# A change to a kernel

A Trainium2 kernel in raw Bass for eight cores. Each change is traced through the code before it is run; then its result is given, and at the end why.

## The inputs

From the reference program:

~~~python
D_MODEL = 1024
BATCH = 8
SEQ = 2048
DEPTH = 1
DEC_BATCH = 128
DEC_SEQ = 8
PAST_LEN = 16384
PAGE_SIZE = 128
D_MIX = D_MODEL
D_REC = D_MIX // 2
D_CONV = D_MIX - D_REC
H_REC = 4
DK = D_REC // H_REC
DV = D_REC // H_REC
CONV_W = 3
D_FF = 4 * D_MODEL
CHUNK = 64
N_MOD = 6
N_IN = 4 * D_REC + 3 * D_CONV
SPLITS = (D_REC, 2 * D_REC, 3 * D_REC, 4 * D_REC,
          4 * D_REC + D_CONV, 4 * D_REC + 2 * D_CONV)
EPS = 1e-6
kernel_name = "hymba_hgrn2_shortconv_adaln_step"
def setup_inputs(seed: int = 0) -> dict:
    key = jax.random.key(seed)
    ks = jax.random.split(key, 16)
    f32 = jnp.float32
    nrm = lambda k, shp, s: jax.random.normal(k, shp, f32) * s
    return {
        "x_prompt": nrm(ks[0], (BATCH, SEQ, D_MODEL), 1.0),
        "x_sample": nrm(ks[1], (DEC_BATCH, DEC_SEQ, D_MODEL), 1.0),
        "state_rec": nrm(ks[2], (DEPTH, DEC_BATCH, H_REC, DK, DV), 1.0),
        "state_conv": nrm(ks[3], (DEPTH, DEC_BATCH, CONV_W - 1, D_CONV), 1.0),
        "c_prompt": nrm(ks[4], (BATCH, D_MODEL), 1.0),
        "c_sample": nrm(ks[5], (DEC_BATCH, D_MODEL), 1.0),
        "lower_bounds": nrm(ks[6], (DEPTH + 1, D_REC), 0.1),
        "w_ada": nrm(ks[7], (DEPTH, D_MODEL, N_MOD * D_MODEL), 0.5 * D_MODEL ** -0.5),
        "b_ada": nrm(ks[8], (DEPTH, N_MOD * D_MODEL), 0.02),
        "w_in": nrm(ks[9], (DEPTH, D_MODEL, N_IN), D_MODEL ** -0.5),
        "w_conv": nrm(ks[10], (DEPTH, CONV_W, D_CONV), CONV_W ** -0.5),
        "g_onorm": 1.0 + nrm(ks[11], (DEPTH, D_REC), 0.02),
        "w_out": nrm(ks[12], (DEPTH, D_MIX, D_MODEL), D_MIX ** -0.5),
        "w_up": nrm(ks[13], (DEPTH, D_MODEL, D_FF), D_MODEL ** -0.5),
        "w_down": nrm(ks[14], (DEPTH, D_FF, D_MODEL), D_FF ** -0.5),
        "g_final": 1.0 + nrm(ks[15], (D_MODEL,), 0.02),
    }
~~~

## The kernel

This version passes the check below. Parts that the changes do not touch are left out, as marked.

~~~python
import heapq
import math
from contextlib import ExitStack
import numpy as np
import concourse.bass as bass
import concourse.mybir as mybir
from concourse.ap import AP
from concourse.bass_utils import run_bass_kernel_spmd
F32 = mybir.dt.float32
BF16 = mybir.dt.bfloat16
ALU = mybir.AluOpType
AF = mybir.ActivationFunctionType
EPS = 1e-6
NCORES = 8
CR8, NCF = 4, 20
CI, CM64, CM8, NCD, CO, CS64, CS8, NCB_ = 0, 128, 256, 384, 384, 512, 1024, 1536
ENGS = ["pe", "act", "dve", "pool", "sp"]
class Buf:
    __slots__ = ("name", "w", "r", "rng", "group", "ov", "dram")
    def __init__(self, name, rng=None, group=None):
        self.name = name
        self.w = None
        self.r = []
        self.rng = rng
        self.group = group
        self.ov = None
class Op:
    __slots__ = ("eng", "fn", "chan", "chn", "cost", "dma", "prio", "idx", "preds", "succ", "nleft", "est", "end",
                 "signal", "cnt", "snap", "wn", "vbs", "__dict__")
class Prog:
    DMA_BW = 330.0
    HW_SHARE = 0.15
    SWDGE_DEPTH = 6
    LAT = {"pe": 200.0, "act": 180.0, "dve": 180.0, "pool": 200.0, "sp": 60.0}
    PE_SLACK = 300.0
    DMA_SLACK = 4000.0
    BANKS = ["B%d" % i for i in range(8)]
    CAPS = {"G": (2, 4), "M": (1, 2), "N": (0, 1), "U": (2, 3), "O": (1, 2), "D": (0, 1), "P": (0, 2), "X": (0, 8)}
    FIFO = "PXU"
    def __init__(self, nc):
        self.nc = nc
        self.ops = []
        self.bufs = {}
        self.chans = {}
        self.base = 0
        self.swdge = []
        self.tenants = []
        self.vb_of = {}
    def bank(self, cls):
        k = len(self.tenants)
        name = "%s~%d" % (cls, k)
        self.bufs[name] = Buf(name)
        self.tenants.append((cls, name))
        self.vb_of[name] = k
        return k, name
    def buf(self, name, rng=None, group=None):
        assert name not in self.bufs, name
        x = self.bufs[name] = Buf(name, rng, group)
        return x
    def b(self, name):
        x = self.bufs.get(name)
        if x is None:
            x = self.bufs[name] = Buf(name)
        return x
    def overlaps(self, x):
        if x.ov is None:
            x.ov = []
            if x.rng is not None:
                for y in self.bufs.values():
                    if y is not x and y.rng is not None and y.rng[0] < x.rng[1] and x.rng[0] < y.rng[1]:
                        if x.group is None or x.group != y.group:
                            x.ov.append(y)
        return x.ov
    def op(self, eng, fn, r=(), w=(), cost=100.0, dma=None, prio=None):
        o = Op()
        o.eng, o.fn, o.cost, o.dma = eng, fn, cost, dma
# ... lines 77 to 81 left out
        preds = {}
        def add(d, raw):
            if d is None or d is o:
                return
            preds[d.idx] = preds.get(d.idx, False) or raw
# ... lines 87 to 95 left out
        o.wn = w[0] if w else "-"
# ... lines 97 to 115 left out
    def schedule(self):
        ops = self.ops
# ... lines 118 to 127 left out
        queue = {"pool": [], "sp": [], "act": []}
# ... lines 129 to 137 left out
        count = {c: 0 for c in self.CAPS}
# ... lines 139 to 141 left out
        def room(o):
            for v in o.vbs:
                if home[v] is None:
                    c = self.tenants[v][0]
                    if c in self.FIFO and v != turn[c][len(turn[c]) - 1]:
                        return False
                    spare = len(idle) - sum(max(0, min(lo - count[k], len(turn[k]))) for k, (lo, hi) in self.CAPS.items() if k != c)
                    if count[c] >= self.CAPS[c][1] or (spare <= 0 if count[c] >= self.CAPS[c][0] else not idle):
                        return False
            return True
        def settle(o):
            for v in o.vbs:
                if home[v] is None:
                    home[v] = idle.pop(0)
                    turn[self.tenants[v][0]].remove(v)
                    count[self.tenants[v][0]] += 1
                    for d in members[last_in[home[v]]] if home[v] in last_in else ():
                        follow.append((o.idx, d.idx))
                    last_in[home[v]] = v
        S = {"seq": 0, "tq": 0.0, "win": 0, "wbusy": 0.0, "cold": True}
        def push(t, kind, o):
            S["seq"] += 1
            heapq.heappush(ev, (t, S["seq"], kind, o))
        def rates():
            hw = [k for k in ("sp", "act") if queue[k]]
            if queue["pool"]:
                r = {k: self.HW_SHARE / len(hw) for k in hw}
                r["pool"] = 1.0 - (self.HW_SHARE if hw else 0.0)
                return r
            return {k: 1.0 / len(hw) for k in hw}
        def next_fluid():
            r = rates()
            return S["tq"] + min(queue[k][0][1] / v for k, v in r.items()) if r else None
# ... lines 175 to 188 left out
        def pe_cost(st, c):
            def roll(to):
                while (S["win"] + 1) * 3413.0 <= to:
                    S["cold"] = S["wbusy"] < 0.5 * 3413.0
                    S["wbusy"] = 0.0
                    S["win"] += 1
# ... lines 195 to 203 left out
            return t - st
        def start(e, now):
            if busy[e]:
                return
# ... lines 208 to 225 left out
            order[e].append(o)
            c = o.cost if o.dma is None else {"pool": 600.0, "sp": 400.0, "act": 80.0}[e]
            if e == "pe":
                c = pe_cost(now, c)
            busy[e] = True
            push(now + c, "free", o)
        def finish(o, now):
            for v in o.vbs:
                left[v] -= 1
                if left[v] == 0:
                    push(now + self.LAT[o.eng] + self.PE_SLACK, "bank", v)
            for q in succ[o.idx]:
                if o.dma is not None:
                    x = now + (0.0 if q.eng == "sp" else self.DMA_SLACK)
                elif q.eng == o.eng:
                    x = now + (60.0 if q.eng != "pe" else 0.0)
                else:
                    x = now + self.LAT[o.eng] + (self.PE_SLACK if q.eng == "pe" else 0.0)
                q.est = max(q.est, x)
                q.nleft -= 1
                if q.nleft == 0:
                    heapq.heappush(late[q.eng], (q.est, q.idx, q))
                    push(max(q.est, now), "ready", q)
        for o in ops:
            if o.nleft == 0:
                heapq.heappush(late[o.eng], (0.0, o.idx, o))
# ... lines 252 to 254 left out
        while True:
            nf = next_fluid()
            if not ev and nf is None:
                break
            if not ev or (nf is not None and nf < ev[0][0]):
                advance(nf + 1e-9)
                continue
# ... lines 262 to 285 left out
    def ordered(self, plan):
        for i, d in plan[2]:
            self.ops[i].preds.append((self.ops[d], False))
        return {e: [self.ops[i] for i in plan[1][e]] for e in ENGS}
    def emit(self, plan):
# ... lines 291 to 345 left out
        with ExitStack() as es:
            esem = {e: es.enter_context(nc.semaphore("sem_" + e)) for e in ["pe", "act", "dve", "pool"]}
            csem = {}
            for i, c in enumerate(self.chans):
                csem[c] = es.enter_context(nc.semaphore("ch%d" % i))
# ... lines 351 to 373 left out
            def _(t):
                run("pe", t)
            @block.scalar
            def _(t):
                run("act", t)
            @block.vector
            def _(t):
                run("dve", t)
            @block.gpsimd
            def _(t):
                run("pool", t)
            @block.sync
            def _(t):
                run("sp", t)
def nfree(ap):
    n = 1
    for d in ap.shape[1:]:
        n *= d
    return n
def build_program():
    return assemble(assemble(None))
def assemble(plan):
    nc = bass.Bass("TRN2", target_bir_lowering=False)
    def din(name, shape):
        return nc.dram_tensor(name, shape, F32, kind="ExternalInput").ap()
    def dout(name, shape):
        return nc.dram_tensor(name, shape, F32, kind="ExternalOutput").ap()
    xp_d = din("xp", [2048, 1024]); xs_d = din("xs", [128, 1024])
    srec_d = din("srec", [16, 128, 512]); scv_d = din("sconvT", [128, 128]); vec_d = din("vecs", [128, 72])
    cc_d = din("ccT", [128, 136]); bg_d = din("b_gate", [2048]); bg4_d = din("b_gate4", [4, 512])
    wada_d = din("w_ada", [12, 128, 4096]); win_d = din("w_in", [7, 128, 4096]); wout_d = din("w_out", [2, 128, 4096])
    wup_d = din("w_up", [8, 128, 4096]); wdn_d = din("w_down", [8, 128, 4096])
    gfin_d = din("g_final", [1024]); cF_d = din("constF", [128, NCF]); cB_d = din("constB", [128, NCD])
    yp_d = dout("yp", [2048, 1024]); ys_d = dout("ys", [128, 1024]); recp_d = dout("recp", [128, 512])
    convp_d = dout("convp", [128, 4, 2]); recs_d = dout("recs", [16, 128, 512]); convs_d = dout("convs", [128, 4, 32])
    wscr_d = nc.dram_tensor("wscr", [16, 128, 4096], BF16, kind="Internal").ap()
    x1_d = nc.dram_tensor("x1", [17, 128, 1024], F32, kind="Internal").ap()
    gate_d = nc.dram_tensor("gates", [17, 2048], F32, kind="Internal").ap()
    P = Prog(nc)
    es = ExitStack()
    es.enter_context(nc.allow_non_contiguous_dma(reason="small one-time strided vector loads / state rows"))
    def mm(specs, r, w, prio=None):
        specs = list(specs)
        def fn(e):
            ins = None
            for (o_, l_, r_, st, sp_) in specs:
                ins = e.matmul(o_, lhsT=l_, rhs=r_, start=st, stop=sp_, skip_group_check=True)
            return ins
        c = sum(max(nfree(s[2]) * 0.4167 + 2.5, 25.0) for s in specs)
        return P.op("pe", fn, r, w, c, prio=prio)
    def tr(specs, r, w, prio=None):
        specs = list(specs)
        def fn(e):
            ins = None
            for (o_, i_, id_) in specs:
                ins = e.transpose(out=o_, in_=i_, identity=id_)
            return ins
        return P.op("pe", fn, r, w, 56.0 * len(specs), prio=prio)
    def act(out, in_, func, r, w, scale=None, bias=None, accum=None, prio=None):
        kw = {}
        c = 70.0 + nfree(in_) * 0.84
        if scale is not None:
            kw["scale"] = scale
            c += 0 if isinstance(scale, float) else 93
        if bias is not None:
            kw["bias"] = bias
            c += 0 if isinstance(bias, float) else 93
        if accum is not None:
            kw["accum_out"] = accum
            c += 93
        return P.op("act", lambda e: e.activation(out=out, in_=in_, func=func, **kw), r, w, c, prio=prio)
    def vec_cost(eng, ap, mode):
        n = nfree(ap)
        return (75.0 + n * 1.042 / mode) if eng == "dve" else (100.0 + n * 2.3)
    def tt(eng, out, in0, in1, op, r, w, prio=None, mode=1.0):
        return P.op(eng, lambda e: e.tensor_tensor(out=out, in0=in0, in1=in1, op=op), r, w, vec_cost(eng, out, mode), prio=prio)
    def ts(eng, out, in0, s1, s2, op0, op1, r, w, prio=None, mode=2.0):
        if op1 is None:
            f = lambda e: e.tensor_scalar(out=out, in0=in0, scalar1=s1, scalar2=None, op0=op0)
        else:
            f = lambda e: e.tensor_scalar(out=out, in0=in0, scalar1=s1, scalar2=s2, op0=op0, op1=op1)
        return P.op(eng, f, r, w, vec_cost(eng, out, mode), prio=prio)
    def stt(out, in0, scalar, in1, op0, op1, r, w, prio=None):
        return P.op("dve", lambda e: e.scalar_tensor_tensor(out=out, in0=in0, scalar=scalar, in1=in1, op0=op0, op1=op1),
                    r, w, vec_cost("dve", out, 1.0) + 45.0, prio=prio)
    def scan(out, d0, d1, r, w, prio=None):
        return P.op("dve", lambda e: e.tensor_tensor_scan(out=out, data0=d0, data1=d1, initial=0.0, op0=ALU.mult, op1=ALU.add),
                    r, w, vec_cost("dve", out, 0.5), prio=prio)
    def copy(eng, out, in_, r, w, prio=None):
        if eng == "act":
            return act(out, in_, AF.Copy, r, w, prio=prio)
        return P.op(eng, lambda e: e.tensor_copy(out=out, in_=in_), r, w, vec_cost(eng, out, 1.0), prio=prio)
    def memset(eng, ap, val, w):
        return P.op(eng, lambda e: e.memset(ap, val), [], w, 200.0)
    def dma(eng, out, in_, r, w, nbytes, prio=None, after=()):
        c = {"pool": 1000.0, "sp": 600.0, "act": 100.0}[eng]
        o = P.op(eng, lambda e: e.dma_start(out=out, in_=in_), r, w, c, dma=float(nbytes), prio=prio)
        o.preds += [(d, True) for d in after]
        return o
    UPORD = (1, 2, 0, 3, 5, 6, 4, 7)
    at = {"p": 0}
    top = {"m": 0}
    def place(name, shape, dt=F32, offset=None):
        n = 1
        for d in shape[1:]:
            n *= d
        size = n * (4 if dt == F32 else 2)
        size = (size + 31) // 32 * 32
        if offset is None:
            offset = at["p"]
            at["p"] += size
        t = nc.alloc_sbuf_tensor_at(name, shape, dt, offset=SB0 + offset)
        return t, (offset, offset + size)
    def one(name, shape, dt=F32, offset=None):
        t, rg = place(name, shape, dt, offset)
        P.buf(name, rg)
        return t
    SB0 = (nc.sbuf_base + 63) // 64 * 64
    SBN = nc.sbuf_usable_end - SB0
    class Ring:
        def __init__(self, name, n, shape, dt=F32, offset=None):
            self.t, self.names, self.i = [], [], 0
            for k in range(n):
                t, rg = place("%s%d" % (name, k), shape, dt, offset)
                if offset is not None:
                    offset = rg[1]
                P.buf("%s%d" % (name, k), rg)
                self.t.append(t)
                self.names.append("%s%d" % (name, k))
            self.end = rg[1]
        def take(self):
            k = self.i % len(self.t)
            self.i += 1
            return self.t[k], self.names[k]
# ... lines 508 to 512 left out
    for j in range(2):
        t, rg = place("wout%d" % j, [128, 8, 512], BF16)
        P.buf("wout%d" % j, rg); wout.append(t); wout_n.append("wout%d" % j)
    wup, wup_n = [], []
    for j in range(8):
        t, rg = place("wup%d" % j, [128, 8, 512], BF16, offset=j * 8192)
        P.buf("wup%d" % j, rg); wup.append(t); wup_n.append("wup%d" % j)
    a0 = at["p"]
    hT = [one("hT%d" % i, [128, 8, 256], BF16) for i in range(2)]
    hT.append(one("hT2", [128, 8, 256], BF16, offset=8 * 8192))
    qdR = Ring("qd", 4, [128, 512], BF16)
    nkR = Ring("nk", 4, [128, 512], BF16)
    k0 = at["p"]
    ktR = Ring("kt", 3, [128, 512], BF16)
    vtR = Ring("vt", 4, [128, 512], BF16)
    sgR = Ring("sg", 4, [128, 512])
    mix = []
    def mix_slot(i, offset=None):
        t, rg = place("mix%d" % i, [128, 8, 256], BF16, offset)
        for j in range(8):
            P.buf("mix%d_%d" % (i, j), (rg[0] + j * 512, rg[0] + (j + 1) * 512))
        mix.append(t)
    mix_slot(0); mix_slot(1)
    TsR = Ring("Ts", 1, [128, 512]); SdR = Ring("Sd", 1, [128, 512])
    SbR = Ring("Sb", 2, [128, 512], BF16)
    smR = Ring("sm", 2, [128, 512], BF16)
    sqR = Ring("sq", 2, [128, 512], BF16)
    ubR = Ring("ub", 2, [128, 2, 260])
    bgr = one("bgr", [128, 512], BF16, offset=at["p"])
    ucar = one("ucar", [128, 4, 32]); uco = one("uco", [128, 4, 32])
    ucR = Ring("uc", 2, [128, 4, 2])
    decR = Ring("dec", 3, [128, 4, 4]); decS = Ring("decs", 1, [128, 4, 16])
    shl = one("shl", [128, 8, 2], BF16); cfe = one("cfe", [128, 8]); ecf = one("ecf", [128, 4])
    lbv = one("lbv", [128, 4]); oml = one("oml", [128, 4]); lnoml = one("lnoml", [128, 4])
    vecT = one("vecT", [128, 72]); scT = one("scT", [128, 8, 17], BF16)
    at["p"] = max(at["p"], a0 + 7 * 8192)
    ada0R = Ring("adaf", 4, [128, 8, 512], BF16, offset=k0)
    uT, _ = place("uT", [128, 32, 384], BF16, offset=a0)
    for i, fc in enumerate([4 * b + i for b in UPORD for i in range(4)]):
        P.buf("uT%d" % fc, (a0 + i * 768, a0 + (i + 1) * 768))
    upos = {fc: i for i, fc in enumerate([4 * b + i for b in UPORD for i in range(4)])}
    u0 = at["p"]
    at["p"] += 24576
    adaR = Ring("ada", 2, [128, 8, 512], BF16, offset=u0)
    WX = Ring("WX", 4, [128, 512], F32, offset=u0 + 16384)
# ... lines 558 to 562 left out
    kmR = Ring("km", 2, [128, 512], BF16, offset=SlR.end)
    wdn, wdn_n = [], []
    for j, off in enumerate((u0, u0 + 8192, u0 + 16384, a0 - 8192, a0 + 24576, a0 + 32768, a0 + 40960, a0 + 49152)):
        t, rg = place("wdn%d" % j, [128, 8, 512], BF16, offset=off)
        P.buf("wdn%d" % j, rg); wdn.append(t); wdn_n.append("wdn%d" % j)
    w0 = at["p"]
    WR = Ring("W", 9, [128, 512])
    class View(Ring):
        def __init__(self, items):
            self.t, self.names, self.i = [x[0] for x in items], [x[1] for x in items], 0
    wall = list(zip(WR.t, WR.names)) + list(zip(WX.t, WX.names))
    NBR = View(wall[0:2]); WT = View(wall[2:5]); WF = View(wall[5:9]); ER = View(wall[9:13])
    h2T, _ = place("h2T", [128, 8, 384], BF16, offset=w0 + 6 * 2048)
    for s in range(3):
        P.buf("h2T%d" % s, (w0 + 6 * 2048, w0 + 9 * 2048), group="h2T")
    xnR = Ring("xn", 2, [128, 1024])
    xrR = Ring("xr", 3, [128, 1024])
    xG = at["p"]
    Gp = one("Gp", [128, 1024]); Gs = one("Gs", [128, 1024])
    xeR = Ring("xe", 2, [128, 1024], F32, offset=xG)
    SbF = (one("rout", [128, 512], F32, offset=xG + 4096), "rout")
    sg2R = Ring("sx", 2, [128, 512], F32, offset=xG + 4096)
    A2R = Ring("A2_", 2, [128, 512], F32, offset=at["p"])
    vt2R = Ring("vx", 2, [128, 512], BF16, offset=at["p"] + 2048)
    mix_slot(2, at["p"])
    cin = one("cin", [128, 8, 17], F32, offset=at["p"]); ctmp = one("ctmp", [128, 8, 17], F32, offset=at["p"] + 544)
    gfin_b = one("gfin_b", [128, 1024])
    modT = one("modT", [128, 32, 17])
    cF = one("cF", [128, NCF]); selb = one("selb", [128, 2], BF16); cB = one("cB", [128, NCB_], BF16)
    stR = Ring("st", 8, [128, 1])
    assert at["p"] <= SBN
    ident = cB[:, CI:CI + 128]; onesb = cB[:, CO:CO + 128]
    badaT = vecT[:, 0:48]; lbT = vecT[:, 48:56].rearrange("p (r h) -> p r h", h=4)
    wcT = vecT[:, 56:68].rearrange("p (j c) -> p j c", c=4); gon = vecT[:, 68:72]
    PSB = {n_: nc.alloc_psum_tensor(n_, [128, 512], F32) for n_ in Prog.BANKS}
    class Banks:
        def __init__(self, cls):
            self.cls = cls
        def take(self):
            k, n = P.bank(self.cls)
            return PSB[plan[0][k] if plan else "B0"], n
    GA, MR, NR, UR, OR, DR, PR, GB = (Banks(c) for c in "GMNUODPX")
    MB2 = 1024 * 512 * 4
    ada_slot = {}
    flat = lambda t: t[:].rearrange("p k n -> p (k n)")
    def load_ada(j):
        t, n = (ada0R if j < 4 else adaR).take()
        ada_slot[j] = (t, n)
        dma("pool", flat(t), wada_d[j], [], [n], MB2)
    def load_in(j):
        dma("pool", flat(win[j]), win_d[j], [], [win_n[j]], MB2)
    def load_out(j):
        dma("pool", flat(wout[j]), wout_d[j], [], [wout_n[j]], MB2)
    def convert(i, after):
        dma("pool", wscr_d[i], wup_d[i] if i < 8 else wdn_d[i - 8], [], ["wscr%d" % i], 1.5 * MB2, after=after)
    up_ops = {}
    def load_up(j):
        up_ops[j] = dma("sp", flat(wup[j]), wscr_d[j], ["wscr%d" % j], [wup_n[j]], MB2 / 2)
    def load_dn(j):
        gate = up_ops.get(4 if j == 2 else 7)
        dma("pool", flat(wdn[j]), wdn_d[j], [], [wdn_n[j]], MB2, after=[gate] if gate else ())
    P.buf("cBm", P.bufs["cB"].rng, "cB")
    dma("sp", cin[:].rearrange("p k n -> p (k n)"), cc_d[:, :], [], ["cin"], 128 * 544)
    dma("pool", cB[:, 0:NCD], cB_d[:, :], [], ["cB"], 128 * 4 * NCD)
    dma("sp", cF[:], cF_d[:, :], [], ["cF"], 128 * 4 * NCF)
    dma("sp", vecT[:], vec_d[:, :], [], ["vecT"], 128 * 288)
    memset("pool", cB[:, CO:CO + 128], 1.0, ["cBm"])
    for c0, n in ((CS64, 64), (CS8, 8)):
        memset("pool", cB[:, c0:c0 + 512], 1.0, ["cBm"])
        memset("pool", cB[:, c0:c0 + 512].rearrange("p (c t) -> p c t", t=n)[:, :, 0:1], 0.0, ["cBm"])
# ... lines 633 to 640 left out
    act(lbv[:], oml[:], AF.Exp, ["oml"], ["lbv"], scale=-1.0)
    ts("dve", oml[:], lbv[:], -1.0, 1.0, ALU.mult, ALU.add, ["lbv"], ["oml"])
    ts("dve", gon, gon, math.sqrt(128.0), None, ALU.mult, None, ["vecT"], ["vecT"])
    mod_bank = {}
    def mod_block(bi, first, j0, out_j0):
        if first:
            mod_bank[0] = DR.take()
        bank, bn = mod_bank[0]
        t, n = ada_slot[bi]
        c0 = 0 if first else 68
        for cj in range(4):
            col = c0 + cj * 17
            mm([(bank[:, col:col + 17], t[:, k, cj * 128:(cj + 1) * 128], scT[:, k, :], k == 0, k == 7) for k in range(8)],
               [n, "scT"], [bn])
        if not first:
            tt("dve", modT[:, out_j0:out_j0 + 8, :], bank[:, 0:136].rearrange("p (a b) -> p a b", b=17),
               badaT[:, j0:j0 + 8].unsqueeze(2).to_broadcast([128, 8, 17]), ALU.add, [bn, "vecT"], ["modT%d" % (out_j0 // 8)])
            if out_j0 in (8, 24):
                ts("dve", modT[:, out_j0:out_j0 + 8, :], modT[:, out_j0:out_j0 + 8, :], 1.0, None, ALU.add, None, ["modT%d" % (out_j0 // 8)], ["modT%d" % (out_j0 // 8)])
    def gate_half(bi, g, half, gt, gt_n):
        t, n = ada_slot[bi]
        bank, bn = DR.take()
        mm([(bank[0:17, :], scT[:, k, :], t[:, k, :], k == 0, k == 7) for k in range(8)], [n, "scT"], [bn])
        c0 = half * 512
        tt("dve", gt[0:17, c0:c0 + 512], bank[0:17, :], gt[0:17, c0:c0 + 512], ALU.add, [bn, gt_n], [gt_n])
    def gates(g, after=()):
        gt, gt_n = xrR.take()
        src = bg_d[g * 1024:(g + 1) * 1024]
        dma("sp", gt[0:17, :], src.partition_broadcast(17), [], [gt_n], 17 * 4096, after=after)
        for half in range(2):
            gate_half((4 if g == 0 else 10) + half, g, half, gt, gt_n)
        dma("sp", gate_d[:, g * 1024:(g + 1) * 1024], gt[0:17, :], [gt_n], ["gated%d" % g], 17 * 4096)
# ... lines 673 to 689 left out
    def bias_rows():
        (b_, bn), (c_, cn) = WT.take(), WT.take()
        dma("sp", b_[0:4, :], bg4_d[:, :], [], [bn], 4 * 2048)
        copy("dve", selb[0:4, :], cF[0:4, 2:4], ["cF"], ["selb"])
        copy("dve", bgr[0:4, :], b_[0:4, :], [bn], ["bgr"])
        tt("dve", c_[0:4, :], b_[0:4, :], bgr[0:4, :], ALU.subtract, [bn, "bgr"], [cn])
        ts("dve", b_[0:4, :], bgr[0:4, :], cF[0:4, 0:1], None, ALU.mult, None, ["bgr", "cF", cn], [bn])
        stt(bgr[0:4, :], c_[0:4, :], cF[0:4, 1:2], b_[0:4, :], ALU.mult, ALU.add, [cn, bn, "cF"], ["bgr"])
    def load_gates(g, sample=True, prompt=True):
        gd = gate_d[:, g * 1024:(g + 1) * 1024]
        if prompt:
            dma("sp", Gp[:], gd[0:1, :].to_broadcast([128, 1024]), ["gated%d" % g], ["Gp"], 128 * 4096)
        if sample:
            dma("sp", Gs[:], AP(gate_d.tensor, 2048 + g * 1024, [[2048, 16], [0, 8], [1, 1024]]), ["gated%d" % g], ["Gs"], 128 * 4096)
    def rstd(src, src_n, junk, junk_n):
        s_, sn = stR.take()
        act(junk, src, AF.Square, [src_n], [junk_n, sn], accum=s_[:])
        act(s_[:], s_[:], AF.Ln, [sn], [sn], scale=1.0 / 1024, bias=EPS)
        act(s_[:], s_[:], AF.Exp, [sn], [sn], scale=-0.5)
        return s_, sn
    def fetch(src_d, rdeps, ring=None, eng="act"):
        x, xn = (ring or xnR).take()
        dma(eng, x[:], src_d, rdeps, [xn], 128 * 4096)
        return x, xn
    def normed(src_d, rdeps, buf=None):
        x, xn = buf or fetch(src_d, rdeps)
        nb, nbn = NBR.take()
        nbv = nb[:].bitcast(BF16)
        s_, sn = rstd(x[:], xn, nbv, nbn)
        ts("dve", nbv, x[:], s_[:], None, ALU.mult, None, [xn, sn], [nbn])
        return nbv, nbn
    def sample_mod(nbv, nbn, dst, dst_n, c0, j_sh, j_sc):
        M, Mn = NR.take()
        Mb = M[:, :].bitcast(BF16)
        tr([(Mb[:, j * 128:(j + 1) * 128], nbv[:, j * 128:(j + 1) * 128], ident) for j in range(8)], [nbn, "cB"], [Mn])
        for jh in range(2):
            W, Wn = WT.take()
            trv = Mb[:, jh * 512:(jh + 1) * 512].rearrange("p (j s t) -> p j s t", s=16, t=8)
            tmv = W[:].rearrange("p (j s t) -> p j s t", s=16, t=8)
            hv = dst[:, jh * 4:(jh + 1) * 4, c0:c0 + 128].rearrange("p j (s t) -> p j s t", t=8)
            scb = AP(modT, (j_sc + 4 * jh) * 17 + 1, [[544, 128], [17, 4], [1, 16], [0, 8]])
            shb = AP(modT, (j_sh + 4 * jh) * 17 + 1, [[544, 128], [17, 4], [1, 16], [0, 8]])
            tt("dve", tmv, trv, scb, ALU.mult, [Mn, "modT%d" % (j_sc // 8)], [Wn])
            tt("dve", hv, tmv, shb, ALU.add, [Wn, "modT%d" % (j_sh // 8)], [dst_n])
    def norm1(kind, ti, eng="act"):
        hi = (0, 2, 1)[hcnt[0]] if hcnt[0] < 3 else (hcnt[0] + 1) % 2
        h, hn = hT[hi], "hT%d" % hi
        hcnt[0] += 1
        if kind == "s":
            nbv, nbn = normed(xs_d[:, :], [])
            sample_mod(nbv, nbn, h, hn, 0, 0, 8)
            return h, hn
        nbs = [normed(None, None, fetch(xp_d[(ti * 2 + b) * 128:(ti * 2 + b + 1) * 128, :], [], None, eng)) for b in range(2)]
        for jh in range(2):
            M, Mn = NR.take()
            Mb = M[:, :].bitcast(BF16)
            for b in range(2):
                tr([(Mb[:, j * 256 + b * 128:j * 256 + (b + 1) * 128], nbs[b][0][:, (jh * 4 + j) * 128:(jh * 4 + j + 1) * 128], ident)
                    for j in range(4)], [nbs[b][1], "cB"], [Mn])
            for j in range(4):
                jj = jh * 4 + j
                ts("dve", h[:, jj, :], Mb[:, j * 256:(j + 1) * 256], modT[:, 8 + jj, 0:1], modT[:, jj, 0:1], ALU.mult, ALU.add,
                   [Mn, "modT0", "modT1"], [hn], mode=1.0)
        return h, hn
    hcnt = [0]
    xs_first = {}
    def norm_first(ti):
        hi = (0, 2, 1)[ti]
        hcnt[0] += 1
        nbs = [normed(None, None, x) for x in xs_first[ti]]
        for jh in range(2):
            M, Mn = NR.take()
            Mb = M[:, :].bitcast(BF16)
            for b in range(2):
                tr([(Mb[:, j * 256 + b * 128:j * 256 + (b + 1) * 128], nbs[b][0][:, (jh * 4 + j) * 128:(jh * 4 + j + 1) * 128], ident)
                    for j in range(4)], [nbs[b][1], "cB"], [Mn])
            copy("act" if jh else "dve", nT[ti][:, jh * 4:(jh + 1) * 4, :], Mb[:, :].rearrange("p (j t) -> p j t", t=256), [Mn], ["nT%d" % ti])
        return hT[hi], "hT%d" % hi
    def load_first(ti):
        xs_first[ti] = [fetch(xp_d[(ti * 2 + b) * 128:(ti * 2 + b + 1) * 128, :], [], xeR if ti == 1 else None, "pool") for b in range(2)]
    def mod_first(ti, shift):
        h, hn = hs[ti]
        for jj in range(8):
            if shift:
                ts("dve", h[:, jj, :], nT[ti][:, jj, :], modT[:, 8 + jj, 0:1], modT[:, jj, 0:1], ALU.mult, ALU.add,
                   ["nT%d" % ti, "modT0", "modT1"], [hn], mode=4.0)
            else:
                ts("dve", h[:, jj, :], nT[ti][:, jj, :], modT[:, 8 + jj, 0:1], None, ALU.mult, None, ["nT%d" % ti, "modT1"], [hn], mode=4.0)
    def shift_first():
        v = modT[:, 0:8, 0:1]
        copy("dve", shl[:, :, 0:1], v, ["modT0"], ["shl"])
        tt("dve", shl[:, :, 1:2], v, shl[:, :, 0:1], ALU.subtract, ["modT0", "shl"], ["shl"])
        bank, bn = DR.take()
        for hd in range(4):
            mm([(bank[:, hd * 2:hd * 2 + 2], win[1][:, k, hd * 128:(hd + 1) * 128], shl[:, k, :], k == 0, k == 7) for k in range(8)],
               [win_n[1], "shl"], [bn])
        copy("dve", cfe[:], bank[:, 0:8], [bn], ["cfe"])
        c3 = cfe[:].rearrange("p (h a) -> p h a", a=2)
        tt("dve", c3[:, :, 0:1], c3[:, :, 0:1], c3[:, :, 1:2], ALU.add, ["cfe"], ["cfe"])
        act(ecf[:], c3[:, :, 0:1].rearrange("p h a -> p (h a)"), AF.Exp, ["cfe"], ["ecf"], scale=-1.0)
    state = {"T": None, "dec": None, "uc": None, "mixi": 0}
    def proj(h, hn, blk, heads, TT):
        bank, bn = GA.take()
        for i, hd in enumerate(heads):
            mm([(bank[:, i * TT:(i + 1) * TT], win[blk][:, k, hd * 128:(hd + 1) * 128], h[:, k, 0:TT], k == 0, k == 7) for k in range(8)],
               [win_n[blk], hn], [bn])
        return bank, bn
    def mixer_tile(kind, ti, last, h, hn, xblk, mark=()):
        TT = 256 if kind == "p" else 128
        NB = TT // 128
        C = 64 if kind == "p" else 8
        NCH = TT // C
        NCB = 128 // C
        NH = 512 // TT
# ... lines 804 to 856 left out
        def hv(d, hd, a, b):
            g, i = hd // NH, hd % NH
            return d[g][0][:, i * TT + a:i * TT + b]
        def dn(d):
            return [d[g][1] for g in range(len(groups))]
# ... lines 862 to 877 left out
        mx = mix[mi]
        mxn = ["mix%d_%d" % (mi, j) for j in range(8)]
        for b in range(NB):
# ... lines 881 to 896 left out
            def inter(ci, sb, sbn):
                mm([(O[:, hd * 128 + ci * C:hd * 128 + (ci + 1) * C], sb[:, hd * 128:(hd + 1) * 128],
                     hv(qd, hd, t0 + ci * C, t0 + (ci + 1) * C), False, ci == NCB - 1) for hd in range(4)], [sbn] + dn(qd), [On])
            def bdec(dt_, c):
                return dt_[:, :, c:c + 1].to_broadcast([128, 4, 128])
# ... lines 902 to 920 left out
            else:
                for ci in range(NCB):
                    S, Sn = SlR.take()
                    dma("sp", S[:], srec_d[ci], [], [Sn], 262144)
                    Sb, sbn = SbR.take()
                    copy("act", Sb[:], S[:], [Sn], [sbn])
                    inter(ci, Sb, sbn)
                    km, kmn = kmR.take()
                    ts("dve", km[:], k_[:], cF[:, CR8 + ci:CR8 + ci + 1], None, ALU.mult, None, [kn, "cF"], [kmn], mode=1.0)
                    U, Un = UR.take()
                    mm([(U[:, hd * 128:(hd + 1) * 128], km[:, hd * 128:(hd + 1) * 128], v_[:, hd * 128:(hd + 1) * 128], True, True)
                        for hd in range(4)], [kmn, vn], [Un])
                    tt("dve", S[:], S[:], U[:, :], ALU.subtract, [Sn, Un], [Sn])
                    tt("pool", v3(S), v3(S), bdec(dec, ci), ALU.mult, [Sn, dec_n], [Sn])
                    dma("sp", recs_d[ci], S[:], [Sn], ["recs%d" % ci], 262144)
            sq, sqn = sqR.take()
            act(sq[:], O[:, :], AF.Square, [On], [sqn])
            M, Mn = MR.take()
            mm([(M[:, :], onesb, sq[:], True, True)], [sqn, "cB"], [Mn])
            R_, rn = WT.take()
            act(R_[:], M[:, :], AF.Ln, [Mn], [rn], bias=128.0 * EPS)
            act(R_[:], R_[:], AF.Exp, [rn], [rn], scale=-0.5)
            tt("dve", R_[:], O[:, :], R_[:], ALU.mult, [On, rn], [rn])
            for g, heads in enumerate(groups):
                h0 = heads[0]
                tt("pool", mx[:, h0:h0 + NH, t0:t0 + 128], R_[:, h0 * 128:(h0 + NH) * 128].rearrange("p (h t) -> p h t", t=128),
                   sg[g][0][:].rearrange("p (h t) -> p h t", t=TT)[:, :, t0:t0 + 128], ALU.mult, [rn, sg[g][1]], [mxn[hd] for hd in heads])
        yield "R"
        if kind == "p":
            uc, ucn = ucR.take()
        css, ys = [], []
        for g, ccs in enumerate(groups):
            bC, nC = proj(h, hn, 5, ccs, TT)
            cs, csn = ER.take()
            copy("act", cs[:], bC[:, :], [nC], [csn])
            css.append((cs, csn))
        yield "C"
        for g, ccs in enumerate(groups):
            cs, csn = css[g]
            bH, nH = proj(h, hn, 6, ccs, TT)
# ... lines 961 to 1002 left out
        yield "B"
        if last or kind == "s":
            dma("sp", convp_d[:, :, :] if kind == "p" else convs_d[:, :, :], uco[:, :, 0:2] if kind == "p" else uco[:], ["uco"], ["convo" + kind], 65536)
        if last:
            Tp, tpn, dp, dpn, cp = state["T"]
            y, yn = SbF
            tt("pool", y[:].rearrange("p (h v) -> p h v", v=128), Tp[:].rearrange("p (h v) -> p h v", v=128),
               dp[:, :, cp:cp + 1].to_broadcast([128, 4, 128]), ALU.mult, [tpn, dpn], [yn])
            dma("sp", recp_d[:, :], y[:], [yn], ["recp"], 262144)
        G, gn = (Gp, "Gp") if kind == "p" else (Gs, "Gs")
        for b in range(NB):
            xr, xrn = xrR.take()
            src = xp_d[(ti * 2 + b) * 128:(ti * 2 + b + 1) * 128, :] if kind == "p" else xs_d[:, :]
            dma("sp", xr[:], src, [], [xrn], 128 * 4096, after=mark)
            for dh in range(2):
                bank, bn = PR.take()
                mm([(bank[:, :], mx[:, j, b * 128:(b + 1) * 128], wout[dh][:, j, :], j == 0, j == 7) for j in range(8)], mxn + [wout_n[dh], gn], [bn])
                W, Wn = WT.take()
                sl = slice(dh * 512, (dh + 1) * 512)
                tt("dve", W[:], bank[:, :], G[:, sl], ALU.mult, [bn, gn], [Wn])
                tt("pool", xr[:, sl], xr[:, sl], W[:], ALU.add, [xrn, Wn], [xrn])
            dma("sp", x1_d[xblk + b], xr[:], [xrn], ["x1_%d" % (xblk + b)], 128 * 4096)
    def norm2(blocks):
        for s, blk in enumerate(blocks):
            nbv, nbn = normed(x1_d[blk], ["x1_%d" % blk])
            if blk == SAMPLE:
                sample_mod(nbv, nbn, h2T, "h2T%d" % s, s * 128, 16, 24)
                continue
            M, Mn = NR.take()
            Mb = M[:, :].bitcast(BF16)
            tr([(Mb[:, j * 128:(j + 1) * 128], nbv[:, j * 128:(j + 1) * 128], ident) for j in range(8)], [nbn, "cB"], [Mn])
            for j in range(8):
                ts("dve", h2T[:, j, s * 128:(s + 1) * 128], Mb[:, j * 128:(j + 1) * 128], modT[:, 24 + j, 0:1], modT[:, 16 + j, 0:1],
                   ALU.mult, ALU.add, [Mn, "modT2", "modT3"], ["h2T%d" % s], mode=1.0)
    def up(blocks):
        N = 128 * len(blocks)
        for fc in [4 * b + i for b in UPORD for i in range(4)]:
            bank, bn = GB.take()
            mm([(bank[:, 0:N], wup[fc // 4][:, k, (fc % 4) * 128:(fc % 4 + 1) * 128], h2T[:, k, 0:N], k == 0, k == 7) for k in range(8)],
               [wup_n[fc // 4]] + ["h2T%d" % s for s in range(len(blocks))], [bn])
            W, Wn = WB.take()
            act(W[:, 0:N], bank[:, 0:N], AF.Relu, [bn], [Wn])
            tt("dve", uT[:, upos[fc], 0:N], W[:, 0:N], bank[:, 0:N], ALU.mult, [Wn, bn], ["uT%d" % fc])
    def down(blocks, first):
        banks = {}
        xr = {}
        for s, blk in enumerate(blocks):
            xr[s] = xrR.take()
            dma("sp", xr[s][0][:], x1_d[blk], ["x1_%d" % blk], [xr[s][1]], 128 * 4096)
        def part(s, dh, a):
            bank, bn = banks[(s, dh)]
            mm([(bank[:, :], uT[:, upos[a * 8 + k], s * 128:(s + 1) * 128], wdn[dh * 4 + a][:, k, :], a == 0 and k == 0, a == 3 and k == 7)
                for k in range(8)], ["uT%d" % (a * 8 + k) for k in range(8)] + [wdn_n[dh * 4 + a]], [bn])
        def evac(s, dh):
            bank, bn = banks[(s, dh)]
            G, gn = (Gs, "Gs") if blocks[s] == SAMPLE else (Gp, "Gp")
            W, Wn = WB.take()
            sl = slice(dh * 512, (dh + 1) * 512)
            x, xn = xr[s]
            tt("dve", W[:], bank[:, :], G[:, sl], ALU.mult, [bn, gn], [Wn])
            tt("pool", x[:, sl], x[:, sl], W[:], ALU.add, [xn, Wn], [xn])
        def final(s):
            x, xn = xr[s]
            W, Wn = WB.take()
            s_, sn = rstd(x[:], xn, W[:].bitcast(BF16), Wn)
            stt(x[:], x[:], s_[:], gfin_b[:], ALU.mult, ALU.mult, [xn, sn, "gfin_b"], [xn])
            blk = blocks[s]
            dst = ys_d[:, :] if blk == SAMPLE else yp_d[blk * 128:(blk + 1) * 128, :]
            dma("sp", dst, x[:], [xn], ["y%d" % blk], 128 * 4096)
# ... lines 1072 to 1104 left out
        if first:
            for dh in range(2):
                for s in range(len(blocks)):
                    banks[(s, dh)] = GB.take()
                for a in range(4):
                    for s in range(len(blocks)):
                        part(s, dh, a)
                for s in range(len(blocks)):
                    evac(s, dh)
            for s in range(len(blocks)):
                final(s)
        else:
            for s in range(len(blocks)):
                if blocks[s] == 15:
                    finish(s)
                    continue
                for dh in range(2):
                    banks[(s, dh)] = GB.take()
                    for a in range(4):
                        part(s, dh, a)
                    evac(s, dh)
                final(s)
    SAMPLE = 16
    tiles = [("p", 0), ("p", 1), ("p", 2), ("p", 3), ("s", 0), ("p", 4), ("p", 5), ("p", 6), ("p", 7)]
    hs = {}
    CONV = [(4, 0), (5, 0), (5, 1), (6, 0), (6, 1), (7, 0), (7, 1), (8, 0)]
    bgroups = [[SAMPLE, 0, 1], [2, 3, 4], [5, 6, 7], [8, 9, 10], [11, 12, 13], [14, 15]]
    conv_i = 0
    late = []
    def gen(n_):
        kind, ti = tiles[n_]
        return mixer_tile(kind, ti, kind == "p" and ti == 7, hs[n_][0], hs[n_][1], SAMPLE if kind == "s" else ti * 2, late if n_ < 3 else ())
    load_first(0)
    load_ada(2); load_ada(3)
    load_in(1)
    load_first(1)
    load_ada(0); load_ada(1)
    load_in(2)
    for n_ in range(2):
        hs[n_] = norm_first(n_)
    mod_block(2, True, 8, 8)
    mod_block(3, False, 8, 8)
    gs = [gen(0), gen(1)]
    def steps(ns, names):
        for step in names:
            for n_ in ns:
                assert next(gs[n_]) == step
    for n_ in range(2):
        mod_first(n_, False)
    steps((0, 1), "A")
    mod_block(0, True, 0, 0)
    mod_block(1, False, 0, 0)
    shift_first()
    for n_ in range(2):
# ... lines 1159 to 1166 left out
    steps((0, 1, 2), "G")
    late.append([o for o in P.ops if o.eng == "pe"][-1])
    bias_rows()
    load_ada(4); load_ada(5)
    load_out(0)
    steps((0, 1, 2), "R")
# ... lines 1173 to 1177 left out
    gates_wide(True)
    dma("sp", ucar[:].rearrange("p c t -> p (c t)"), scv_d[:, :], [], ["ucar"], 128 * 512, after=late)
    for g_ in gs:
        for _ in g_:
            pass
    load_ada(6); load_ada(7)
    def late_mod(q):
        for i in range(2):
            mod_block(6 + 2 * q + i, i == 0, 24 + 8 * q, 16 + 8 * q)
    for n_ in range(3, len(tiles)):
        t0op = len(P.ops)
        if n_ + 1 < len(tiles):
            hs[n_ + 1] = norm1(*tiles[n_ + 1])
        for step in gen(n_):
            if n_ == 3 and step == "F":
                late_mod(0)
                load_ada(8); load_ada(9)
            if n_ == 3 and step == "R":
                late_mod(1)
                load_ada(10); load_ada(11)
            if n_ == 4 and step == "Q":
                gates(1)
            if step == "R":
                ends = {o.wn: o for o in P.ops[t0op:] if o.eng == "pe" and o.wn[0] == "O"}
                for b, o in enumerate(ends.values()):
                    for _ in range(CONV.count((n_, b))):
                        convert(UPORD[conv_i], [o])
                        conv_i += 1
            if step == "B" and n_ + 1 == len(tiles):
                WB = View(wall[2:6])
                for j in UPORD[:7]:
                    load_up(j)
                norm2(bgroups[0])
        if n_ == 6:
            load_dn(0); load_dn(1)
    load_up(7)
    load_gates(1)
    dma("sp", gfin_b[:], gfin_d.partition_broadcast(128), [], ["gfin_b"], 128 * 4096)
    for j in range(2, 8):
        load_dn(j)
    WT = WB
    for n_, bl in enumerate(bgroups):
        up(bl)
        if n_ + 1 < len(bgroups):
            norm2(bgroups[n_ + 1])
        down(bl, n_ == 0)
    if plan is None:
        es.close()
        return P.schedule()
    P.emit(plan)
    es.close()
    return nc
def _consts():
    cf = np.zeros((128, NCF), np.float32)
# ... lines 1232 to 1244 left out
_CACHE = {}
def kernel(x_prompt, x_sample, state_rec, state_conv, c_prompt, c_sample, lower_bounds, w_ada, b_ada,
# ... lines 1247 to 1254 left out
    blk = lambda w: np.ascontiguousarray(f(w).reshape(8, 128, -1, 512).transpose(2, 1, 0, 3).reshape(-1, 128, 4096))
    wdn = f(w_down)[0].reshape(4, 8, 128, 2, 512).transpose(3, 0, 2, 1, 4).reshape(8, 128, 4096)
# ... lines 1257 to 1272 left out
    R = res.results
# ... lines 1274 to 1282 left out
~~~

## The check

Each version is built for the chip and then run in the instruction-level simulator with its race detector on. The run must end, and the outputs must be finite and agree with the reference within bounds. A version can fail by a data race, a semaphore race, a deadlock, NaN or inf, wrong values, a read of memory that it has not written, or a refusal by the build. The simulator fills memory that was never written with NaN and refuses most reads of bytes that still belong to an earlier tile.

## Change 1, to the kernel above

~~~diff
--- before.py
+++ after.py
@@ -34,6 +34,7 @@
     LAT = {"pe": 200.0, "act": 180.0, "dve": 180.0, "pool": 200.0, "sp": 60.0}
     PE_SLACK = 300.0
     DMA_SLACK = 4000.0
+    POOL_SLACK = 3000.0
     BANKS = ["B%d" % i for i in range(8)]
     CAPS = {"G": (2, 4), "M": (1, 2), "N": (0, 1), "U": (2, 3), "O": (1, 2), "D": (0, 1), "P": (0, 2), "X": (0, 8)}
     FIFO = "PXU"
@@ -235,7 +236,9 @@
                 if left[v] == 0:
                     push(now + self.LAT[o.eng] + self.PE_SLACK, "bank", v)
             for q in succ[o.idx]:
-                if o.dma is not None:
+                if q.dma is not None and q.eng == "pool" and o.dma is None:
+                    x = now + self.LAT[o.eng] + self.POOL_SLACK
+                elif o.dma is not None:
                     x = now + (0.0 if q.eng == "sp" else self.DMA_SLACK)
                 elif q.eng == o.eng:
                     x = now + (60.0 if q.eng != "pe" else 0.0)
@@ -406,7 +409,6 @@
     gfin_d = din("g_final", [1024]); cF_d = din("constF", [128, NCF]); cB_d = din("constB", [128, NCD])
     yp_d = dout("yp", [2048, 1024]); ys_d = dout("ys", [128, 1024]); recp_d = dout("recp", [128, 512])
     convp_d = dout("convp", [128, 4, 2]); recs_d = dout("recs", [16, 128, 512]); convs_d = dout("convs", [128, 4, 32])
-    wscr_d = nc.dram_tensor("wscr", [16, 128, 4096], BF16, kind="Internal").ap()
     x1_d = nc.dram_tensor("x1", [17, 128, 1024], F32, kind="Internal").ap()
     gate_d = nc.dram_tensor("gates", [17, 2048], F32, kind="Internal").ap()
     P = Prog(nc)
@@ -532,6 +534,7 @@
         for j in range(8):
             P.buf("mix%d_%d" % (i, j), (rg[0] + j * 512, rg[0] + (j + 1) * 512))
         mix.append(t)
+    m0 = a0 + 32768
     mix_slot(0); mix_slot(1)
     TsR = Ring("Ts", 1, [128, 512]); SdR = Ring("Sd", 1, [128, 512])
     SbR = Ring("Sb", 2, [128, 512], BF16)
@@ -575,6 +578,9 @@
     h2T, _ = place("h2T", [128, 8, 384], BF16, offset=w0 + 6 * 2048)
     for s in range(3):
         P.buf("h2T%d" % s, (w0 + 6 * 2048, w0 + 9 * 2048), group="h2T")
+    h2T0, _ = place("h2T0", [128, 8, 384], BF16, offset=m0)
+    for s in range(3):
+        P.buf("h2T0_%d" % s, (m0, m0 + 6144), group="h2T0")
     xnR = Ring("xn", 2, [128, 1024])
     xrR = Ring("xr", 3, [128, 1024])
     xG = at["p"]
@@ -613,14 +619,10 @@
         dma("pool", flat(win[j]), win_d[j], [], [win_n[j]], MB2)
     def load_out(j):
         dma("pool", flat(wout[j]), wout_d[j], [], [wout_n[j]], MB2)
-    def convert(i, after):
-        dma("pool", wscr_d[i], wup_d[i] if i < 8 else wdn_d[i - 8], [], ["wscr%d" % i], 1.5 * MB2, after=after)
-    up_ops = {}
     def load_up(j):
-        up_ops[j] = dma("sp", flat(wup[j]), wscr_d[j], ["wscr%d" % j], [wup_n[j]], MB2 / 2)
+        dma("pool", flat(wup[j]), wup_d[j], [], [wup_n[j]], MB2)
     def load_dn(j):
-        gate = up_ops.get(4 if j == 2 else 7)
-        dma("pool", flat(wdn[j]), wdn_d[j], [], [wdn_n[j]], MB2, after=[gate] if gate else ())
+        dma("pool", flat(wdn[j]), wdn_d[j], [], [wdn_n[j]], MB2)
     P.buf("cBm", P.bufs["cB"].rng, "cB")
     dma("sp", cin[:].rearrange("p k n -> p (k n)"), cc_d[:, :], [], ["cin"], 128 * 544)
     dma("pool", cB[:, 0:NCD], cB_d[:, :], [], ["cB"], 128 * 4 * NCD)
@@ -943,7 +945,7 @@
             tt("dve", R_[:], O[:, :], R_[:], ALU.mult, [On, rn], [rn])
             for g, heads in enumerate(groups):
                 h0 = heads[0]
-                tt("pool", mx[:, h0:h0 + NH, t0:t0 + 128], R_[:, h0 * 128:(h0 + NH) * 128].rearrange("p (h t) -> p h t", t=128),
+                tt("dve" if last else "pool", mx[:, h0:h0 + NH, t0:t0 + 128], R_[:, h0 * 128:(h0 + NH) * 128].rearrange("p (h t) -> p h t", t=128),
                    sg[g][0][:].rearrange("p (h t) -> p h t", t=TT)[:, :, t0:t0 + 128], ALU.mult, [rn, sg[g][1]], [mxn[hd] for hd in heads])
         yield "R"
         if kind == "p":
@@ -1020,26 +1022,26 @@
                 W, Wn = WT.take()
                 sl = slice(dh * 512, (dh + 1) * 512)
                 tt("dve", W[:], bank[:, :], G[:, sl], ALU.mult, [bn, gn], [Wn])
-                tt("pool", xr[:, sl], xr[:, sl], W[:], ALU.add, [xrn, Wn], [xrn])
+                tt("dve" if last else "pool", xr[:, sl], xr[:, sl], W[:], ALU.add, [xrn, Wn], [xrn])
             dma("sp", x1_d[xblk + b], xr[:], [xrn], ["x1_%d" % (xblk + b)], 128 * 4096)
-    def norm2(blocks):
+    def norm2(blocks, h2T, pre):
         for s, blk in enumerate(blocks):
-            nbv, nbn = normed(x1_d[blk], ["x1_%d" % blk])
+            nbv, nbn = normed(None, None, fetch(x1_d[blk], ["x1_%d" % blk], None, "sp"))
             if blk == SAMPLE:
-                sample_mod(nbv, nbn, h2T, "h2T%d" % s, s * 128, 16, 24)
+                sample_mod(nbv, nbn, h2T, pre + "%d" % s, s * 128, 16, 24)
                 continue
             M, Mn = NR.take()
             Mb = M[:, :].bitcast(BF16)
             tr([(Mb[:, j * 128:(j + 1) * 128], nbv[:, j * 128:(j + 1) * 128], ident) for j in range(8)], [nbn, "cB"], [Mn])
             for j in range(8):
                 ts("dve", h2T[:, j, s * 128:(s + 1) * 128], Mb[:, j * 128:(j + 1) * 128], modT[:, 24 + j, 0:1], modT[:, 16 + j, 0:1],
-                   ALU.mult, ALU.add, [Mn, "modT2", "modT3"], ["h2T%d" % s], mode=1.0)
-    def up(blocks):
+                   ALU.mult, ALU.add, [Mn, "modT2", "modT3"], [pre + "%d" % s], mode=1.0)
+    def up(blocks, h2T, pre):
         N = 128 * len(blocks)
         for fc in [4 * b + i for b in UPORD for i in range(4)]:
             bank, bn = GB.take()
             mm([(bank[:, 0:N], wup[fc // 4][:, k, (fc % 4) * 128:(fc % 4 + 1) * 128], h2T[:, k, 0:N], k == 0, k == 7) for k in range(8)],
-               [wup_n[fc // 4]] + ["h2T%d" % s for s in range(len(blocks))], [bn])
+               [wup_n[fc // 4]] + [pre + "%d" % s for s in range(len(blocks))], [bn])
             W, Wn = WB.take()
             act(W[:, 0:N], bank[:, 0:N], AF.Relu, [bn], [Wn])
             tt("dve", uT[:, upos[fc], 0:N], W[:, 0:N], bank[:, 0:N], ALU.mult, [Wn, bn], ["uT%d" % fc])
@@ -1127,9 +1129,7 @@
     SAMPLE = 16
     tiles = [("p", 0), ("p", 1), ("p", 2), ("p", 3), ("s", 0), ("p", 4), ("p", 5), ("p", 6), ("p", 7)]
     hs = {}
-    CONV = [(4, 0), (5, 0), (5, 1), (6, 0), (6, 1), (7, 0), (7, 1), (8, 0)]
     bgroups = [[SAMPLE, 0, 1], [2, 3, 4], [5, 6, 7], [8, 9, 10], [11, 12, 13], [14, 15]]
-    conv_i = 0
     late = []
     def gen(n_):
         kind, ti = tiles[n_]
@@ -1185,7 +1185,6 @@
         for i in range(2):
             mod_block(6 + 2 * q + i, i == 0, 24 + 8 * q, 16 + 8 * q)
     for n_ in range(3, len(tiles)):
-        t0op = len(P.ops)
         if n_ + 1 < len(tiles):
             hs[n_ + 1] = norm1(*tiles[n_ + 1])
         for step in gen(n_):
@@ -1197,29 +1196,25 @@
                 load_ada(10); load_ada(11)
             if n_ == 4 and step == "Q":
                 gates(1)
-            if step == "R":
-                ends = {o.wn: o for o in P.ops[t0op:] if o.eng == "pe" and o.wn[0] == "O"}
-                for b, o in enumerate(ends.values()):
-                    for _ in range(CONV.count((n_, b))):
-                        convert(UPORD[conv_i], [o])
-                        conv_i += 1
             if step == "B" and n_ + 1 == len(tiles):
                 WB = View(wall[2:6])
                 for j in UPORD[:7]:
                     load_up(j)
-                norm2(bgroups[0])
+                norm2(bgroups[0], h2T0, "h2T0_")
         if n_ == 6:
             load_dn(0); load_dn(1)
     load_up(7)
     load_gates(1)
     dma("sp", gfin_b[:], gfin_d.partition_broadcast(128), [], ["gfin_b"], 128 * 4096)
-    for j in range(2, 8):
+    for j in (2, 3, 4, 6, 7):
         load_dn(j)
     WT = WB
     for n_, bl in enumerate(bgroups):
-        up(bl)
+        up(bl, *((h2T, "h2T") if n_ else (h2T0, "h2T0_")))
+        if n_ == 0:
+            load_dn(5)
         if n_ + 1 < len(bgroups):
-            norm2(bgroups[n_ + 1])
+            norm2(bgroups[n_ + 1], h2T, "h2T")
         down(bl, n_ == 0)
     if plan is None:
         es.close()
~~~

### Trace

1. The diff, hunk by hunk.
- `POOL_SLACK = 3000.0` and a new first branch in `finish`: a time estimate for a successor that is a Pool DMA.
- `wscr_d` goes: DRAM scratch and its names `wscr0..15`.
- `m0 = a0 + 32768`; new tensor `h2T0`, [128,8,384] bf16, with bufs `h2T0_0..2` at (m0, m0+6144), group `h2T0`.
- `convert` and `up_ops` go; `load_up` becomes a Pool DMA from `wup_d`; `load_dn` loses `after=`.
- Two `tensor_tensor` calls of the last tile move from Pool to DVE.
- `norm2` and `up` take a tensor and a name prefix; the x1 fetch moves from the ACT queue to SP.
- `CONV`, `conv_i`, `t0op` and the conversion loop go.
- Group 0 uses `h2T0`, later groups `h2T`; `load_dn(5)` moves behind `up` of group 0.

2. `finish`. The branch sets only `x`, which feeds `q.est`; `q.nleft -= 1` runs as before. Could a longer estimate form a cycle? Each engine's order comes from one simulated run in which an op becomes ready only after its predecessors have issued events, and `ordered` adds the bank edges from `follow`, which go from a later tenant to members of an earlier one. An estimate changes which legal order is picked. Parts of `start`, `advance` and `run` are left out; the printed lines show no new way for an op to precede its predecessor.

3. Leftover names. `wscr_d` was used by `convert` and `load_up`; both uses are gone. `up_ops` was used by `load_dn`; gone. `t0op`, `CONV` and `conv_i` were used only in the removed loop. `a0` is set before `m0`. Tensor names: `h2T` and `h2T0` differ. Buf names: `h2T0,h2T1,h2T2` against `h2T0_0,h2T0_1,h2T0_2`, so `assert name not in self.bufs` holds. No operand is left nameless.

4. Layout above a0, in bytes. hT0 and hT1 are 4096 each: 0..8192. qd 4×1024: ..12288. nk: ..16384. kt 3×1024: ..19456. vt: ..23552. sg 4×2048: ..31744. mix0: 31744..35840. mix1: 35840..39936. Ts: ..41984. `h2T0` is 32768..38912, so it lies over mix0 (bufs 2 to 7) and mix1 (bufs 0 to 5). uT spans 0..24576 and wdn4 24576..32768; neither meets it. wdn5 spans 32768..40960 and covers it wholly. Space does not grow, because the offset is explicit.

5. wdn5 against `h2T0`. Does the new weight load overwrite the activation before `up` has read it? The order in the trace is `up(bl, h2T0, ...)`, then `load_dn(5)`. `overlaps` tests `y.rng[0] < x.rng[1] and x.rng[0] < y.rng[1]`, with wdn5's group None, so all three `h2T0_s` are found. All bufs are registered before the first op, so the cached `ov` is complete. The DMA waits for the matmuls. Indices 0,1 then 2,3,4,6,7 then 5 cover all eight.

6. `h2T0` against mix. `norm2(bgroups[0], h2T0, ...)` is traced at yield "B" of n_=8. After that yield the same generator still traces `mm([(bank, mx[:, j, ...], wout...` over `mxn`. Is the last tile's `mx` one of the two covered slots? If it were, trace order would put the overwrite before the read: ordered, race-free and wrong. The tile's slot is `mix[mi]`, and the assignment of `mi` is in left-out lines. The printed facts are: `"mixi": 0` is a running count; `mix_slot(2, ...)` makes three slots; there are nine tiles. Rotation over three gives 0,1,2,0,1,2,0,1,2, so the last tile takes slot 2, at the `gfin_b` range. Slots 0 and 1 then belong to n_=6 and n_=7, whose output projections are traced earlier, so the writes of `h2T0` get WAR edges. Rotation over two after the first tiles would leave the last tile in a covered slot.

7. Does anything printed forbid slot 2 for a late tile? Its range is shared with `A2R`, `vt2R`, `cin`, `ctmp` and `gfin_b`. `cin` belongs to setup. `gfin_b` is loaded after the tile loop, and overlap tracking makes that DMA wait for the mix2 readers. Thus the three-slot rotation is consistent, but not proved; this stays an open risk.

8. First group through `norm2`. Blocks are 16, 0, 1. s=0 uses `sample_mod` with dst columns 0..127; s=1 and s=2 write columns 128..383 with names `h2T0_1` and `h2T0_2`. `up` reads N=384 columns and lists all three names. Every byte read is written. For n_=1 `norm2` writes `h2T` and `up` reads `h2T`; group 5 has two blocks, N=256, all written.

9. Fetch on SP. `fetch(x1_d[blk], ["x1_%d"], None, "sp")` returns (x, xn), and `normed(None, None, buf)` unpacks it. The x1 store and this load both go through SP; the Trainium skill's DMA page says one queue does not order two DMAs and the completion semaphore is needed. The dependency on `x1_%d` remains a RAW predecessor, so the wait is not replaced by queue order. The xn ring was already filled by Pool and ACT DMAs, so mixed issuers on it are not new.

10. `load_up` on Pool. The transfer casts F32 to BF16. The DMA page allows a cast only on SWDGE, and Pool is that queue; the form equals `load_in`. Shapes are [128,4096] on both sides. Is win still needed? `load_up(UPORD[:7])` is traced at "B", after the last `proj`, and 7 (over wout0) is loaded after the loop. The overlap edges from win readers close the WAR. wdn0..2 sit at u0 onward and wdn3 over wout1, so without the removed `after` gates the range edges still hold; the gates delayed bandwidth only, as they named wup loads into other bytes.

11. DVE swaps. `mx` is bf16 in SBUF, `R_` and `sg` F32 in SBUF, all starting at partition 0; the same for `xr` and `W`. DVE takes two SBUF inputs in one quadrant without the hang condition. The same-engine read of `R_` after a DVE write needs a semaphore by the VectorE page; the neighbouring chain `tt("dve", R_...)` then this op is a RAW pair in `preds`, like `ts` after `ts` on `oml`. The wait emission in `emit` is partly left out.

12. Pool queue. Seven wup loads, then wdn loads, sit among Pool compute. wdn5 waits for `up(0)`, which needs all wup loads. These are traced earlier, and the scheduler places wdn5 only once ready, so nothing it needs stands behind it.

13. Weighing. The one serious risk is the `h2T0` write over mix0/mix1 while the last tile's `mx` is still to be read; the three-slot rotation suggested by `mix_slot(2, ...)` and nine tiles puts that tile in slot 2, and range overlap edges close the rest. If that reading fails, finite wrong values come first. No certain fault is seen; the forecast is a pass.

Verdict before the run: it passes the check (chance of passing: 77 in 100).

### Result

The version passed the check. It also gave the right result on a Trainium2 chip.

## Why change 1 passed

A near version failed with a data race:

~~~text
RaceCondition: Single-core race (core 0)
WRITE(wdn4_143) without proper synchronization with prior op READ(h2T0_157) which is PE instruction #3254, but this WRITE is only synchronized with PE instructions through #3237. The current op is SDMA packets on SWDGE queue 0 (qPoolDynamic) engines 0,1,2,3,4,5,6,7,8,9,10,11,12,13,14,15 (#40 on engine 0).
Prior Instruction I-3724 :  PE Matmult out=[dt.float32@B1_set:[[512, 128], [1, 384]]] in=[dt.bfloat16@h2T0_157_set:[[3072, 128], [1, 384]], dt.bfloat16@wup1_53_set+256:[[4096, 128], [1, 128]]] start_tensor_calc=True stop_tensor_calc=False tile_size=(128, 128) tile_position=(0, 0) 
[cut]
~~~

From that version to this one:

~~~diff
--- before.py
+++ after.py
@@ -535,5 +535,5 @@
             P.buf("mix%d_%d" % (i, j), (rg[0] + j * 512, rg[0] + (j + 1) * 512))
         mix.append(t)
-    m0 = at["p"]
+    m0 = a0 + 32768
     mix_slot(0); mix_slot(1)
     TsR = Ring("Ts", 1, [128, 512]); SdR = Ring("Sd", 1, [128, 512])
@@ -1207,9 +1207,11 @@
     load_gates(1)
     dma("sp", gfin_b[:], gfin_d.partition_broadcast(128), [], ["gfin_b"], 128 * 4096)
-    for j in range(2, 8):
+    for j in (2, 3, 4, 6, 7):
         load_dn(j)
     WT = WB
     for n_, bl in enumerate(bgroups):
         up(bl, *((h2T, "h2T") if n_ else (h2T0, "h2T0_")))
+        if n_ == 0:
+            load_dn(5)
         if n_ + 1 < len(bgroups):
             norm2(bgroups[n_ + 1], h2T, "h2T")
~~~

Group 0's activation `h2T0` shares bytes with down-projection weights. The place that could most easily break is a weight load traced before `up(...)` has read it. Relative to a0, `h2T0` is 32768..38912, wdn4 is 24576..32768 and wdn5 is 32768..40960. Wdn4 therefore only touches its edge, and wdn5 covers it. `load_dn(5)` stands after `up`, so its write is traced after the reads and can take a WAR edge.

In the near version `m0 = at["p"]` is a0+31744 (8192 hT, 4096 qd, 4096 nk, 3072 kt, 4096 vt, 8192 sg). `h2T0` was 31744..37888, sharing 1024 bytes with wdn4, and `for j in range(2, 8)` traced both wdn4 and wdn5 before `up`. The message names exactly WRITE(wdn4) against an `up` matmul reading `h2T0` and wup1, with PE waits only through #3237 and the read at #3254. Moving `m0` removes the wdn4 overlap; moving `load_dn(5)` orders the other. A wdn5 race with `m0` moved alone is likely, not run.

The rule comes from the code and the message: for SBUF buffers that share bytes, dependencies follow trace order, so an overwrite must be traced after the last read. The tracking lines in `op` are partly left out.

The trace in hindsight. The forecast was right. Step 5 decided it, with step 4's byte ranges, which recount correctly and show wdn4 ending where `h2T0` begins.

Step 11 has no support in the printed lines for "like `ts` after `ts` on `oml`": they show one DVE op on `oml`, preceded by an ACT `act(lbv[:], oml[:], ...)`; a printed DVE chain is `tt` then `ts` on `modT`.

Step 6 guessed the mix rotation, since `mi` is set in left-out lines; the pass makes slot 2 for the last tile likely. Its "ordered, race-free and wrong", and step 13's "finite wrong values come first", do not hold up: in the near version an overwrite traced before the read of an overlapping buffer was reported as a data race.

Step 12 miscounts the Pool queue: all eight wup loads are on it, and `load_dn(0); load_dn(1)` are traced at n_ == 6, before them. Step 1's `wscr0..15` should be `wscr0..7`: the scratch had sixteen slots, but `CONV` and `load_up` named only eight. Neither changes the forecast. Steps 2, 5 and 11 lean on partly left-out tracking and wait code. The pass, on chip too, supports the WAR edge for wdn5 and the DVE chain's waits, on the schedule that was run.

To carry over. When a buffer is laid over space that later weight loads reuse, add up the byte ranges to the last kilobyte and check that every overlapping load is traced after the buffer's last read.
